# A change to a kernel

A Trainium2 kernel in raw Bass. Each change is traced through the code before it is run; then its result is given, and at the end why.

## The inputs

From the reference program:

~~~python
D_MODEL = 1024
BATCH = 1
SEQ = 256
DEPTH = 2
GRID_W = 64
CTX_LEN = 256
N_EVEN = (DEPTH + 1) // 2
N_ODD = DEPTH // 2
D_FF = 4 * D_MODEL
N_MOD = 6
EPS = 1e-6
F32 = jnp.float32
MLA_HEADS = 8
MLA_NOPE = 64
MLA_ROPE = 32
MLA_V = 64
MLA_QK = MLA_NOPE + MLA_ROPE
MLA_Q_RANK = 3 * D_MODEL // 8
MLA_KV_RANK = D_MODEL // 4
ROPE_THETA = 10000.0
Q_BLOCK = 128
GLA_HEADS = 4
GLA_DK = 64
GLA_DV = 128
GLA_GATE_RANK = 16
GLA_GATE_NORM = 16.0
GLA_CHUNK = 64
GDN_HEADS = 8
GDN_DK = 64
GDN_DV = 128
GDN_CONV = 3
GDN_CHUNK = 64
EVEN_SPLITS = (MLA_Q_RANK, MLA_KV_RANK, MLA_ROPE,
               GLA_HEADS * GLA_DK, GLA_HEADS * GLA_DK, GLA_HEADS * GLA_DV, GLA_HEADS * GLA_DV,
               2 * GLA_GATE_RANK)
EVEN_IN = 2240
MIX_WIDTH = MLA_HEADS * MLA_V + GLA_HEADS * GLA_DV
GDN_QKV = 2 * GDN_HEADS * GDN_DK + GDN_HEADS * GDN_DV
ODD_SPLITS = (GDN_QKV, GDN_HEADS * GDN_DV, 2 * GDN_HEADS, 2 * GDN_HEADS)
ODD_IN = 3104
GDN_WIDTH = GDN_HEADS * GDN_DV
ATT_HEADS = 8
def setup_inputs(seed=0):
    out = dict(first_inputs(seed))
    for name, value in second_inputs(seed + 1).items():
        if name != "x":
            out[name + "_2"] = value
    return out
def setup_inputs(seed=0):
    import zlib
    import numpy as np
    out = dict(_drawn_inputs(seed))
    spreads = {}
    factors = {'mla_q_norm': 8.0,
     'mla_kv_norm': 5.23,
     'gla_gate_bias': 3.865,
     'gla_o_norm': 3.458,
     'gdn_o_norm': 2.942,
     'conv_b_2': 25.657,
     'b_igate_2': 64.0,
     'attn_out_norm_2': 8.026,
     'mlstm_out_norm_2': 14.235}
    for name, (base, spread) in spreads.items():
        noise = np.random.default_rng([zlib.crc32(name.encode()), seed]).standard_normal(out[name].shape)
        drawn = base * np.exp(spread * noise) if base else spread * noise
        out[name] = jnp.asarray(drawn.astype(out[name].dtype))
    for name, factor in factors.items():
        out[name] = (out[name] * factor).astype(out[name].dtype)
    return out
~~~

## The kernel

This version passes the check below. Parts that the changes do not touch are left out, as marked.

~~~python
import math
from contextlib import ExitStack
import numpy as np
import concourse.bass as bass
from concourse import mybir
F32 = mybir.dt.float32
F32R = mybir.dt.float32r
I32 = mybir.dt.int32
U32 = mybir.dt.uint32
ALU = mybir.AluOpType
ACT = mybir.ActivationFunctionType
AX = mybir.AxisListType
ds = bass.ds
P = 128
D = 1024
KD = D // P
TL = 256
# ... lines 18 to 34 left out
N_MOD = 48
FIRST = 16
GROUP = 4
ROWS = 2
GDN_ORDER = [0, 2, 4, 6, 1, 3, 5, 7]
LEVELS = 6
def small_layout():
    common = [
        ("eps", 1), ("ident", P), ("ones", P), ("block64", P), ("tri_f", P), ("tri_b", P),
        ("ada_b", 2 * N_MOD), ("b_mod", 2 * N_MOD), ("norm1", 2 * KD), ("norm2", 2 * KD),
# ... lines 45 to 128 left out
def layout_small(x):
    out = np.zeros((P, SMALL_W), np.float32)
    def put(name, value):
        at, _, width = SMALL[name]
# ... lines 133 to 141 left out
    for name, key in (("ada_b", "ada_b"), ("b_mod", "b_mod_2"), ("norm1", "norm1_w"), ("norm2", "norm2_w"),
# ... lines 143 to 163 left out
def down_panels(w):
    n = w.shape[0] // PC
    return list(w.reshape(n, 2, P, D).transpose(0, 2, 1, 3).reshape(n, P, PANEL))
def layout_panels(x):
# ... lines 168 to 171 left out
    feat = np.concatenate([cq, ckv, np.zeros((D, 32), np.float32), glow, kpe, kpe, gq, gk, gg], axis=1)
# ... lines 173 to 190 left out
    ab = w[:, 3072:].reshape(D, 4, GDN_HEADS)[:, :, GDN_ORDER].reshape(KD, P, 32)
# ... lines 192 to 194 left out
    for l in range(2):
# ... lines 196 to 198 left out
        feat = tall(np.concatenate([cq, ki, ki, qm, km, ka, om, np.zeros((D, P), np.float32)], axis=1))
        small = np.concatenate([wi, im, fm, np.zeros((D, 16), np.float32)], axis=1)
# ... lines 201 to 212 left out
def layout_rows(x):
    return np.concatenate([w.T.reshape(N_MOD, P, D) for w in (*x["ada_w"], *x["w_mod_2"])])
def layout_conditions(x):
    c = np.stack([x["c"][0], x["c_ctx"].reshape(D), x["c_2"][0]])
    return np.ascontiguousarray(np.broadcast_to(c, (P, 3, D)))
# ... lines 218 to 225 left out
class Program:
    def __init__(self, nc, ctx, panels, rows, conditions, small, xin, pos, out):
        self.nc, self.ctx = nc, ctx
# ... lines 229 to 238 left out
        self.mod1 = [self.sb(f"mod1_{l}", [P, N_MOD, 2]) for l in range(2)]
        self.mod2 = [self.sb(f"mod2_{l}", [P, N_MOD, 1]) for l in range(2)]
# ... lines 241 to 247 left out
        self.slots = self.sb("mod_rows", [P, ROWS, D])
        self.cond = [self.sb(f"silu_condition_{v}", [P, D]) for v in range(2)]
# ... lines 250 to 256 left out
    def sb(self, name, shape, dt=F32, ctx=None):
        return (ctx or self.ctx).enter_context(self.nc.sbuf_tensor(name + self.suffix, shape, dt))
# ... lines 259 to 261 left out
        _, at, width = SMALL[name]
        return self.cst[:, at:at + width]
    def take(self, count, sem, per_panel, first=0):
        ms = list(range(self.m, self.m + count))
        self.m += count
        for j, m in enumerate(ms):
            self.ends[m] = (sem, first + per_panel * (j + 1))
        return ms
# ... lines 270 to 293 left out
    def presplit(self, count=2):
        @self.block.scalar
        def _(act):
            self.split_upto("act", act, self.m + count - 1)
        @self.block.vector
        def _(dve):
            self.split_upto("dve", dve, self.m + count - 1)
# ... lines 301 to 330 left out
        landed, ready = self.sem(f"{name}_landed"), self.sem(f"{name}_ready")
# ... lines 332 to 340 left out
    def first_modulation(self, name, ready, mod, bias, scope):
        nc, groups = self.nc, FIRST // GROUP
        buf = self.sb(f"{name}_rows", [P, FIRST, D], ctx=scope)
        junk = self.sb(f"{name}_junk", [P, 2, D], ctx=scope)
# ... lines 345 to 367 left out
    def row_work(self, name, groups, buffers, free, ready):
        nc, nb = self.nc, len(buffers)
        rows = [(at + i, g, nv, mod, col + i) for g, (at, count, nv, mod, col, _) in enumerate(groups)
                for i in range(count)]
        products = [sum(r[2] for r in rows[:i + 1]) for i in range(len(rows))]
        landed = [self.sem(f"{name}_rows_landed_{s}") for s in range(nb)]
        done = self.sem(f"{name}_row_products")
        out = [self.sem(f"{name}_modulation_ready_{g}") for g in range(len(groups))]
        taken = [0]
        @self.block.gpsimd
        def _(pool):
            for w in free:
                pool.wait_ge(*w)
            for i, (at, _, _, _, _) in enumerate(rows):
                if i >= nb:
                    pool.wait_ge(done, products[i - nb])
                pool.dma_start(buffers[i % nb], self.rows[at, :, :]).then_inc(landed[i % nb], 16)
        def take(dve, count):
            for i in range(taken[0], min(taken[0] + count, len(rows))):
                _, g, nv, mod, col = rows[i]
                if i == 0:
                    for w in ready:
                        dve.wait_ge(*w)
                dve.wait_ge(landed[i % nb], 16 * (i // nb + 1))
                row = buffers[i % nb]
                for v in range(nv):
                    before = products[i] - nv + v
                    if nv > 1 and before:
                        dve.wait_ge(done, before)
                    nc.vector.scalar_tensor_tensor(
                        row if v == nv - 1 else self.scratch[:], row, 1.0, self.cond[v][:], ALU.mult, ALU.mult,
                        accum_out=mod[:, col, v:v + 1]).then_inc(done, 1)
                if i + 1 == len(rows) or rows[i + 1][1] != g:
                    _, count_g, _, _, first, bias = groups[g]
                    dve.wait_ge(done, products[i])
                    part = mod[:, first:first + count_g, 0:nv]
                    nc.vector.tensor_tensor(part, part, spread(bias[:, first:first + count_g], 2, nv),
                                            ALU.add).then_inc(out[g], 1)
                taken[0] = i + 1
        return take, [[(sem, 1)] for sem in out]
# ... lines 408 to 416 left out
        sq_ready, summed, root_ready, ready = (
            self.sem(f"{name}_{s}") for s in ("squares_ready", "summed", "root_ready", "rstd_ready"))
# ... lines 419 to 456 left out
        h_ready, ready = self.sem(f"{name}_high_ready"), self.sem(f"{name}_split_ready")
# ... lines 458 to 469 left out
    def norm_modulate(self, name, weight, mod, nv, shift, scale, n, high, low, ready, bank=0, work=None,
# ... lines 471 to 473 left out
        with ExitStack() as tmp:
# ... lines 475 to 494 left out
            r, _, r_ready = self.rstd(tmp, name, x, ready, [list(range(KD))], n, D, self.c("ones"), bank, work,
# ... lines 496 to 523 left out
    def linear(self, name, panels, per_panel, nblocks, product, evac, x_ready, engines=("dve", "act"),
               banks=(0, 1, 2, 3), after=(), beside=None, rising=False, prior=None, info=None, carry=True, first_out=None):
# ... lines 526 to 528 left out
        ms = self.take(panels, done, per_panel)
# ... lines 530 to 539 left out
        def _(pe):
            for w in x_ready if not rising else []:
                pe.wait_ge(*w)
            for q in range(nblocks):
                m = ms[q // per_panel]
                if q % per_panel == 0:
                    if beside is not None:
                        beside("pe", pe, q // per_panel)
# ... lines 548 to 552 left out
                if rising and q == 0:
# ... lines 554 to 556 left out
        def take_out(which, eng):
            for w in after:
                eng.wait_ge(*w)
            for p, m in enumerate(ms):
                self.split_upto(which, eng, m + 1 if carry else min(m + 1, ms[-1]))
                if beside is not None:
                    beside(which, eng, p)
# ... lines 564 to 597 left out
    def copy_out(self, target):
        def evac(q, which, eng, bank):
            dst = target(q)
            src = bank[:, 0:dst.shape[-1]]
            if which == "act":
                return self.nc.scalar.activation(dst, src, ACT.Copy)
            return self.nc.vector.tensor_copy(dst, src)
        return evac
# ... lines 606 to 614 left out
    def feed_forward(self, name, chunks, gated, n, high, low, a_ready, y, y_free, beside=None):
# ... lines 616 to 621 left out
        up_done, down_done, r_ready, h_ready, hh_ready, hid_ready, y_ready = (
            self.sem(f"{name}_{s}") for s in ("up_products", "down_products", "activated", "hidden_ready",
                                              "hidden_high", "hidden_split", "added"))
# ... lines 625 to 631 left out
        for kind, c, u in kinds:
            if kind == "up":
                m_of[kind, c, u] = self.take(1, up_done, 1, c * ups + u)[0]
            else:
                m_of[kind, c, u] = self.take(1, down_done, signals, signals * c)[0]
# ... lines 637 to 665 left out
        def pe_down_kept(pe, cs, q=None):
# ... lines 667 to 670 left out
            for o in range(KD):
                last = self.product3(sums[:, o, :],
                                     lambda k: self.wh[:, m % 2, k * D + o * P:k * D + (o + 1) * P],
                                     lambda k: self.wl[:, m % 2, k * D + o * P:k * D + (o + 1) * P],
# ... lines 675 to 677 left out
        def pe_down_added(pe, cs, q=None):
# ... lines 679 to 682 left out
            for g in range(4):
                if cs > 0 or g >= 2:
                    pe.wait_ge(y_ready, c * 4 + (g - 1))
                for o in (2 * g, 2 * g + 1):
                    last = self.product3(ps[:, 4 + o % 4, 0:n],
                                         lambda k: self.wh[:, m % 2, k * D + o * P:k * D + (o + 1) * P],
                                         lambda k: self.wl[:, m % 2, k * D + o * P:k * D + (o + 1) * P],
# ... lines 690 to 741 left out
        def step(which, up, high_or_low, add, rows=lambda eng, point: None):
# ... lines 743 to 781 left out
        def _(dve):
# ... lines 783 to 788 left out
            if beside is None:
                turn(step("dve", dve_up, dve_low, add), dve)
            else:
                body = step("dve", dve_up, dve_low, add, beside)
# ... lines 793 to 802 left out
        nc, ready, half = self.nc, self.sem(f"{name}_added_to_x"), n // nv
# ... lines 804 to 816 left out
def whole_split(pr, scope, name, a, ready, n):
    nc = pr.nc
    pr.presplit()
    high = pr.sb(f"{name}_h", [P, KD, n], F32R, ctx=scope)
    low = pr.sb(f"{name}_l", [P, KD, n], F32R, ctx=scope)
# ... lines 822 to 839 left out
def even_mixer(pr, high, low, a_ready, mod, tmp_a, beside):
# ... lines 841 to 849 left out
    proj = pr.linear("even_in", 7, 2, 14, pr.features(high, low, N, KD, tall_offset),
                     pr.copy_out(target), a_ready, beside=beside, rising=True, info=in_info)
    vals = pr.linear("even_v", 2, 4, 8, pr.tokens(high, low, 4, PC, KD),
                     pr.copy_out(lambda q: gv[:, q % 4, (q // 4) * PC:(q // 4 + 1) * PC]), [], prior=in_info,
                     beside=lambda which, eng, p: beside(which, eng, p + 7))
    tmp_a.close()
    ready = proj + vals
# ... lines 857 to 1006 left out
        r, _, r_ready = pr.rstd(t, "gla_norm", gla, gla_ready, [[0], [1], [2], [3]], N, GLA_DV, c("ones"))
# ... lines 1008 to 1021 left out
def mla(pr, pa, y, ready):
    nc, ps, c = pr.nc, pr.ps, pr.c
    N = TA
    scope = ExitStack()
    qT = pr.sb("mla_q", [P, MLA_HEADS, N], ctx=scope)
    kT = pr.sb("mla_k", [P, MLA_HEADS, N], ctx=scope)
    v = pr.sb("mla_v", [P, 4, 512], ctx=scope)
    kr = pr.sb("mla_k_rope", [P, N], ctx=scope)
    with ExitStack() as t:
# ... lines 1031 to 1067 left out
        pr.after_mla = (k_full, 1)
# ... lines 1069 to 1082 left out
        v_ready = pr.linear("mla_uv", 1, 4, 4, pr.tokens(ckh, ckl, 4, 512, 2),
                            pr.copy_out(lambda q: v[:, q, :]), [], prior=k_info)
        ready = q_ready + k_ready + v_ready + [(k_full, 1)]
# ... lines 1086 to 1108 left out
    scope.close()
    return [(out, 4)]
def attention(pr, scope, name, ntasks, spec, scale, width, ready, mask=None):
    nc, ps, c = pr.nc, pr.ps, pr.c
    keys = max(spec(n)["keys"] for n in range(ntasks))
    prob = pr.sb(f"{name}_prob", [P, 2, keys], ctx=scope)
    prob_t = pr.sb(f"{name}_prob_t", [P, 2, keys], ctx=scope)
    stat = pr.sb(f"{name}_stat", [P, 4, ntasks], ctx=scope)
    logit = pr.sb(f"{name}_logits", [P, 2, keys], ctx=scope) if mask else None
# ... lines 1118 to 1193 left out
def odd_mixer(pr, mod, scope, norm_w, ready, beside):
# ... lines 1195 to 1197 left out
    y = pr.sb("odd_y", [P, H, TL], ctx=scope)
# ... lines 1199 to 1213 left out
    g_ready = pr.linear("odd_g", 4, 2, 8, pr.features(high, low, TL, KD, tall_offset),
                        pr.copy_out(lambda q: gate[:, q, :]), a_ready, info=g_info,
                        beside=lambda which, eng, p: beside(which, eng, 2))
    ab_ready = pr.linear("odd_ab_in", 1, 4, 4, pr.tokens(high, low, 4, 32, KD),
                         pr.copy_out(lambda q: ab[:, q, :]), [], prior=g_info, info=ab_info,
                         beside=lambda which, eng, p: beside(which, eng, 2))
# ... lines 1220 to 1236 left out
    def beside_v(which, eng, p):
        beside(which, eng, 3)
        if which == "act" and p:
            silu_of(eng, v_info, (2 * p - 2, 2 * p - 1), v_act)
    def beside_qk(which, eng, p):
        beside(which, eng, 3)
# ... lines 1243 to 1260 left out
    pr.linear("odd_v", 4, 2, 8, pr.features(high, low, N, KD, tall_offset), conv_out(8),
              [], engines=("dve",), prior=ab_info, info=v_info, beside=beside_v)
    pr.linear("odd_qk", 4, 2, 8, pr.features(high, low, N, KD, tall_offset), conv_out(0),
              [], engines=("dve",), prior=v_info, info=qk_info, beside=beside_qk, carry=False)
# ... lines 1265 to 1271 left out
        r, _, r_ready = pr.rstd(t, "odd_k", pre[:, 4:8, :], [(qk_act, 8)], [[0], [1], [2], [3]], N, 1, c("block64"))
# ... lines 1273 to 1278 left out
        r, _, r_ready = pr.rstd(t, "odd_q", pre[:, 0:4, 0:TL], [(normed, 1)], [[0], [1], [2], [3]], TL, 1,
                                c("block64"), bank=4)
# ... lines 1281 to 1376 left out
    w_t = [by_half(pr.slots[:, d, :]) for d in range(2)]
# ... lines 1378 to 1785 left out
    pr.after_rule = (u_done, 2 * STEPS)
# ... lines 1787 to 1796 left out
        r, _, r_ready = pr.rstd(t, "odd_norm", y[:], [(o_out, lats)], [[h] for h in range(H)],
                                TL, GDN_DV, c("ones"), meanwhile=gated)
# ... lines 1799 to 1814 left out
    angles_ready, ready = pr.sem("angles_ready"), pr.sem("rope_tables_ready")
# ... lines 1816 to 1839 left out
def post_add(pr, name, y, y_ready, mod, gate, weight, bank, squares=None, scaled=None):
    nc, ready, normed = pr.nc, pr.sem(f"{name}_added_to_x"), pr.sem(f"{name}_normed")
    scaled = y if scaled is None else scaled
    with ExitStack() as t:
        r, _, r_ready = pr.rstd(t, name, y, y_ready, [list(range(KD))], TL, D, pr.c("ones"), bank, squares)
# ... lines 1845 to 1860 left out
def hybrid_mixer(pr, l, mod, scope, cos, sin, pre_w, tables, qr):
# ... lines 1862 to 1864 left out
    high = high_y = pr.sb("mix_h", [P, KD, N], F32R, ctx=scope)
    low = low_y = pr.sb("mix_l", [P, KD, N], F32R, ctx=scope)
# ... lines 1867 to 1947 left out
    pr.linear("mix_in", 4, 2, 8, pr.features(high, low, N, KD, tall_offset), block_out(0), a_ready,
              engines=who[:8], rising=True, beside=beside_first, info=a_info, first_out=conv_first(0))
    pr.linear("mix_small_in", 1, 2, 2, pr.tokens(high, low, 2, 32, KD), pr.copy_out(lambda q: sm[:, q, :]), [],
# ... lines 1951 to 1959 left out
    pr.linear("mix_q_up", 1, 8, 8, pr.features(cq_h, cq_l, N, 2, lambda q, k: (q * 2 + k) * P),
              pr.copy_out(lambda q: qr[:, (q + 4) % 8, :]), [(cq_split, 1)], prior=sm_info, info=q_info,
              beside=beside_q)
# ... lines 1963 to 2006 left out
    vals = lambda dst: pr.copy_out(lambda q: dst[:, q % 2, (q // 2) * PC:(q // 2 + 1) * PC])
    pr.linear("mix_v_in", 2, 2, 4, pr.tokens(high, low, 2, PC, KD), vals(vt), [], engines=("act",),
              prior=q_info, info=vt_info, beside=beside_values)
# ... lines 2010 to 2104 left out
    pr.linear("mix_rest", 6, 2, 11, pr.features(high, low, N, KD, tall_offset), block_out(8), [],
              engines=who[8:], prior=vt_info, info=b_info, beside=beside_rest, first_out=conv_first(8))
# ... lines 2107 to 2133 left out
    pr.linear("mix_vm_in", 2, 2, 4, pr.tokens(high, low, 2, PC, KD), vals(vm), [], engines=("act",),
              prior=b_info, info=vm_info, beside=beside_last)
# ... lines 2136 to 2143 left out
    (s_done, logits_out, max_ready, p_ready, t_done, t_out, o_done, o_squared, o_rooted, o_summed, o_scaled,
     a_turned, m_turned, m_t_done, m_t_out, m_done, m_squared, m_summed, m_rooted, m_scaled, m_gated, y_high,
     y_split) = (pr.sem(f"mix_{x}") for x in (
# ... lines 2147 to 2149 left out
         "y_split"))
# ... lines 2151 to 2227 left out
    def _(act):
# ... lines 2229 to 2240 left out
        def squares(signal, count, dst, bank):
            act.wait_ge(*count)
# ... lines 2243 to 2269 left out
    def _(dve):
# ... lines 2271 to 2277 left out
                "p b (h n) -> p (b h) n", n=w), spread(amask[:, i, 0:w], 1, n), ALU.add))
            order = mx[:, i, lo:hi].rearrange("p (j r) -> p r j", r=2)
            neg = nmx[:, i, lo:hi]
            last = nc.vector.tensor_reduce(order, dst.rearrange("p (r j) n -> p r j n", r=2), AX.X, ALU.max)
            last.then_inc(logits_out, 1)
            dve.wait_ge(logits_out, g + 1)
            nc.vector.tensor_scalar(neg, mx[:, i, lo:hi], -ATT_D ** -0.5, None, ALU.mult).then_inc(max_ready, 1)
        def scale(ssum, inverse, out, root, dim, rooted, summed):
            ch.then(dve, nc.vector.scalar_tensor_tensor(out, ssum, 1.0 / dim, inverse, ALU.mult, ALU.mult))
            nc.vector.tensor_tensor(out, out, inverse, ALU.mult).then_inc(summed, 1)
            dve.wait_ge(rooted, 1)
            ch.then(dve, nc.vector.reciprocal(root, root))
        logits(0)
        logits(1)
        logits(2)
        dve.wait_ge(ml_scored, 8)
        ch.then(dve, nc.vector.scalar_tensor_tensor(den, den, -1.0, den, ALU.mult, ALU.max))
        dve.wait_ge(em_ready, 1)
        ch.then(dve, nc.vector.tensor_tensor(den, den, em, ALU.max))
        ch.then(dve, nc.vector.reciprocal(inv, den))
        pr.split_upto("dve", dve, pr.m)
        dve.wait_ge(m_squared, 2)
        ch.then(dve, nc.vector.tensor_reduce(ml_ss, hm_sq.rearrange("p i (h n) -> p i h n", n=P), AX.X, ALU.add))
        scale(ml_ss, inv, ml_t, ml_root, ML_D, m_rooted, m_summed)
        ch.then(dve, nc.vector.tensor_tensor(ml_f, ml_root, inv, ALU.mult))
        for i, bank in enumerate((7, 4)):
            nc.vector.tensor_tensor(hm[:, i, :].rearrange("p (h n) -> p h n", n=P),
                                    ps[:, bank, :].rearrange("p (h n) -> p h n", n=P),
                                    spread(ml_f[:, i], 2, P), ALU.mult).then_inc(m_scaled, 1)
        dve.wait_ge(p_ready, 16)
        ch.then(dve, nc.vector.reciprocal(inv_a, total))
        pr.split_upto("dve", dve, pr.m + 1)
        dve.wait_ge(om_sigmoid, 1)
        for b in range(4):
            dve.wait_ge(m_turned, 2 * (b // 2) + 2)
            nc.vector.scalar_tensor_tensor(ym[:, b, :], ps[:, (6, 7)[b // 2], (b % 2) * N:(b % 2 + 1) * N],
                                           c("mlstm_out")[:, 4 * l + b:4 * l + b + 1], pj[:, OM + b, :],
                                           ALU.mult, ALU.mult).then_inc(m_gated, 1)
        for b in range(4):
            dve.wait_ge(y_high, b + 1)
            nc.vector.tensor_tensor(low_y[:, 4 + b, :], ym[:, b, :], high_y[:, 4 + b, :].bitcast(F32),
                                    ALU.subtract).then_inc(y_split, 1)
        dve.wait_ge(o_squared, 2)
        ch.then(dve, nc.vector.tensor_reduce(ss, att_sq.rearrange("p i (h n) -> p i h n", n=64), AX.X, ALU.add))
        scale(ss, inv_a, t2, root_a, ATT_D, o_rooted, o_summed)
        ch.then(dve, nc.vector.tensor_tensor(f_a, root_a, inv_a, ALU.mult))
        for i, bank in enumerate((5, 0)):
            nc.vector.tensor_tensor(att_n[:, i, :].rearrange("p (h n) -> p h n", n=64),
                                    ps[:, bank, :].rearrange("p (h n) -> p h n", n=64),
                                    spread(f_a[:, i], 2, 64), ALU.mult).then_inc(o_scaled, 1)
        for b in range(4):
            dve.wait_ge(y_high, 4 + 2 * (b // 2) + 2)
            nc.vector.scalar_tensor_tensor(low_y[:, b, :], ps[:, (4, 5)[b // 2], (b % 2) * N:(b % 2 + 1) * N],
                                           c("attn_out")[:, 4 * l + b:4 * l + b + 1], high_y[:, b, :].bitcast(F32),
                                           ALU.mult, ALU.subtract).then_inc(y_split, 1)
    inner.close()
    return high_y, low_y, [(y_split, KD)]
def build(nc, panels, rows, conditions, small, xin, pos, out):
    with ExitStack() as ctx:
        pr = Program(nc, ctx, panels, rows, conditions, small, xin, pos, out)
        const_in, late_in, x_in = (pr.sem(f"{n}_landed") for n in ("constants", "later_constants", "x"))
        ends = [sum(len(p) for p in PLANS[:i + 1]) for i in range(len(PLANS))]
        ada_b = [pr.c("ada_b")[:, l * N_MOD:(l + 1) * N_MOD] for l in range(2)]
        b_mod = [pr.c("b_mod")[:, l * N_MOD:(l + 1) * N_MOD] for l in range(2)]
        norm = lambda name, l: pr.c(name)[:, l * KD:(l + 1) * KD]
        def mixer_out(name, y, ready, mod, nv, n, scope, mod_ready=()):
            with ExitStack() as t:
                high, low, y_split = whole_split(pr, t, name, y[:, :, 0:n], ready, n)
                got = pr.linear(name, 4, 2, 8, pr.features(high, low, n, KD, tall_offset),
                                pr.add_gated(mod, 16, nv, n), y_split, engines=("dve",), after=mod_ready, rising=True)
            scope.close()
            return got
        def mlp(l, mod, nv, n, ready, work, rows):
            with ExitStack() as t:
                take, outs = work(t)
                beside = lambda eng, point: take(eng, rows.get(point, 0))
                y = pr.sb(f"mlp{l}_y", [P, KD, n], ctx=t)
                high = pr.sb(f"mlp{l}_a_h", [P, KD, n], F32R, ctx=t)
                low = pr.sb(f"mlp{l}_a_l", [P, KD, n], F32R, ctx=t)
                a_ready = pr.norm_modulate(f"norm2_{l}", norm("norm2", l), mod, nv, 24, 32, n, high, low,
# ... lines 2358 to 2363 stand in the diff
            def _(sp):
                for w in ready:
                    sp.wait_ge(*w)
                sp.dma_start(out, src).then_inc(stored, 16)
                sp.wait_ge(stored, 16)
        pair = ExitStack()
        pr.scratch = pr.sb("mod_scratch", [P, D], ctx=pair)
        def layer0():
            mod = pr.mod1[0]
            silu_ready = pr.silu("c", pr.conditions[:, 0:2, :], pr.cond)
            first = ExitStack()
            load, mod_ready = pr.first_modulation("mod1_0a", silu_ready + [(const_in, 16)], mod, ada_b[0], first)
            @pr.block.sync
            def _(sp):
                load(sp, 0)
                sp.dma_start(pr.cst[:, 0:SMALL_FIRST], small[:, 0:SMALL_FIRST]).then_inc(const_in, 16)
                load(sp, 1)
                sp.dma_start(pr.xT[:], xin).then_inc(x_in, 16)
                load(sp, 2)
                load(sp, 3)
            first.close()
            pr.stream(ends[0])
            slots = [pr.slots[:, i, :] for i in range(ROWS)]
            take, (rest_ready,) = pr.row_work("mod1_0b", [(FIRST, 24, 2, mod, FIRST, ada_b[0])], slots, [], silu_ready)
            beside = lambda which, eng, p: take(eng, 3) if which == "dve" else None
            ab = ExitStack()
            pr.y = pr.sb("even_y", [P, KD, TA], ctx=ab)
            pr.pa = pr.sb("even_pa", [P, 6, TA], ctx=ab)
            pr.pb_scope = ExitStack()
            pr.pb = pr.sb("even_pb", [P, 8, TA], ctx=pr.pb_scope)
            pr.gv = pr.sb("even_gv", [P, 4, 512], ctx=pr.pb_scope)
            tmp_a = ExitStack()
            high = pr.sb("a0_h", [P, KD, TA], F32R, ctx=tmp_a)
            low = pr.sb("a0_l", [P, KD, TA], F32R, ctx=tmp_a)
            a_ready = pr.norm_modulate("norm1_0", norm("norm1", 0), mod, 2, 0, 8, TA, high, low,
                                       mod_ready + [(x_in, 16)], work=pr.y, scaled_x=pr.pb)
            ready = even_mixer(pr, high, low, a_ready, mod, tmp_a, beside)
            ready = mixer_out("even_out", pr.y, ready, mod, 2, TA, ab, rest_ready)
            rest = FIRST + 24
            groups = [(rest, N_MOD - rest, 2, mod, rest, ada_b[0]), (N_MOD, FIRST, 2, pr.mod1[1], 0, ada_b[1]),
                      (N_MOD + FIRST, N_MOD - FIRST, 1, pr.mod1[1], FIRST, ada_b[1])]
            mlp(0, mod, 2, TA, ready, lambda t: pr.row_work(
                "mod1_0c", groups, slots + [more[:] for more in [pr.sb(f"mod_rows_{i}", [P, D], ctx=t) for i in (2, 3)]],
                [ready[0]], rest_ready), {1: 4})
        def layer1():
            @pr.block.sync
            def _(sp):
                sp.dma_start(pr.cst[:, SMALL_SHARED:SMALL_SHARED + SMALL_W - SMALL_FIRST],
                             small[:, SMALL_FIRST:]).then_inc(late_in, 16)
            pr.stream(ends[1])
            mod = pr.mod1[1]
            silu_ready = pr.silu("c2", pr.conditions[:, 2:3, :], pr.cond[1:])
            pr.cond.reverse()
            slots = [pr.slots[:, i, :] for i in range(ROWS)]
            take, _ = pr.row_work("mod2_0a", [(2 * N_MOD, 34, 1, pr.mod2[0], 0, b_mod[0])], slots, [], silu_ready)
            beside = lambda which, eng, count: take(eng, count) if which == "dve" else None
            scope = ExitStack()
            y, ready = odd_mixer(pr, mod, scope, norm("norm1", 1), [(late_in, 16)], beside)
# ... lines 2422 to 2428 stand in the diff
                r, a, r_ready = pr.rstd(t, "final", x, lambda k: [(ready[0][0], k + 1)], [list(range(KD))], TL, D, pr.c("ones"))
                @pr.block.vector
                def _(dve):
                    for w in r_ready:
                        dve.wait_ge(*w)
                    pr.dve_chain.then(dve, nc.vector.tensor_tensor(x, x, r[:].broadcast_to([P, KD, TL]), ALU.mult))
                    nc.vector.tensor_tensor(x, x, spread(norm("final", 0), 2, TL), ALU.mult).then_inc(done, 1)
        def second(l):
# ... lines 2437 to 2448 stand in the diff
                    act.dma_start(pr.pos_sb[:], pos).then_inc(pos_in, 16)
                tables = lambda: rope_tables(pr, pos_in, pr.cos, pr.sin)
            with ExitStack() as t:
                out_y = pr.sb("mix_out", [P, KD, TL], ctx=t)
                high, low, y_split = hybrid_mixer(pr, l, mod, t, pr.cos, pr.sin, norm("mix_pre", l), tables, out_y)
# ... lines 2454 to 2472 stand in the diff
                store(ready, pr.xT[:, :, 0:TL])
        layers = [layer0, layer1, lambda: second(0), lambda: second(1)]
        for layer in layers:
            with nc.cleanup_on_exit():
                with nc.Block() as pr.block:
                    pr.layer_m = pr.m
                    layer()
            pair.close()
            if layer is layer1:
                pr.pos_sb = pr.sb("positions", [P, TL], I32)
                pr.cos, pr.sin = pr.sb("rope_cos", [P, TL]), pr.sb("rope_sin", [P, TL])
def kernel(**inputs):
    from concourse import bacc
    from concourse.bass_utils import run_bass_kernel_spmd
    x = {name: np.asarray(value) for name, value in inputs.items()}
    residual = np.concatenate([x["x"][0], x["ctx"][0]]).reshape(TA, KD, P).transpose(2, 1, 0)
    arrays = {
        "panels": layout_panels(x),
        "rows": layout_rows(x),
        "conditions": layout_conditions(x),
        "small": layout_small(x),
        "x_features": np.ascontiguousarray(residual),
        "positions": np.ascontiguousarray(np.broadcast_to(x["positions_2"], (P, TL))),
    }
    nc = bacc.Bacc("TRN2", target_bir_lowering=False, num_devices=1)
    args = [nc.dram_tensor(f"{n}_dram", a.shape, mybir.dt.from_np(a.dtype), kind="ExternalInput").ap()
            for n, a in arrays.items()]
    out = nc.dram_tensor("out_dram", (P, KD, TL), F32, kind="ExternalOutput").ap()
    build(nc, *args, out)
    got = run_bass_kernel_spmd(nc, [{f"{n}_dram": a for n, a in arrays.items()}], core_ids=[0])
    return got.results[0]["out_dram"].transpose(2, 1, 0).reshape(1, TL, D)
~~~

## The check

Each version is built for the chip and then run in the instruction-level simulator with its race detector on. The run must end, and the outputs must be finite and agree with the reference within bounds. A version can fail by a data race, a semaphore race, a deadlock, NaN or inf, wrong values, a read of memory that it has not written, or a refusal by the build. The simulator fills memory that was never written with NaN and refuses most reads of bytes that still belong to an earlier tile.

## Change 1, to the kernel above

~~~diff
--- before.py
+++ after.py
@@ -2358,6 +2358,8 @@
                                            lambda k: [(ready[0][0], k + 1)], bank=4, scaled_x=y)
                 y, y_ready = pr.feed_forward(f"mlp{l}", D_FF // 256, False, n, high, low, a_ready, y, [], beside)
                 return pr.add_feed_forward(f"mlp{l}", y, y_ready + (outs[0] if l == 0 else []), mod, 40, nv, n)
+        def more_slots(scope, count):
+            return [pr.sb(f"more_rows_{i}", [P, D], ctx=scope)[:] for i in range(count)]
         def store(ready, src):
             stored = pr.sem("out_stored")
             @pr.block.sync
@@ -2422,7 +2424,8 @@
             ready = mixer_out("odd_out", y, ready, mod, 1, TL, scope)
             ready = mlp(1, mod, 1, TL, ready, lambda t: pr.row_work(
                 "mod2_0b", [(2 * N_MOD + 34, 14, 1, pr.mod2[0], 34, b_mod[0]),
-                            (3 * N_MOD, 16, 1, pr.mod2[1], 0, b_mod[1])], slots, [pr.after_rule], []), {1: 1, 2: 1})
+                            (3 * N_MOD, 16, 1, pr.mod2[1], 0, b_mod[1])], slots + more_slots(t, 4), [pr.after_rule, ready[0]], []),
+                {1: 1, 2: 1})
             done = pr.sem("final_normed")
             with ExitStack() as t:
                 x = pr.xT[:, :, 0:TL]
@@ -2437,12 +2440,9 @@
             pr.suffix = f"_{l}"
             pr.stream(ends[2 + l])
             mod = pr.mod2[l]
-            take = lambda eng, count: None
             tables = lambda: []
             if l == 0:
                 slots = [pr.slots[:, i, :] for i in range(ROWS)]
-                take, _ = pr.row_work("mod2_next", [(3 * N_MOD + 16, N_MOD - 16, 1, pr.mod2[1], 16, b_mod[1])],
-                                      slots, [], [])
                 pos_in = pr.sem("positions_landed")
                 @pr.block.scalar
                 def _(act):
@@ -2454,19 +2454,21 @@
                 order = [4, 5, 6, 7, 0, 1, 2, 3]
                 ready = pr.linear("mix_out", 4, 2, 8,
                                   pr.features(high, low, TL, KD, tall_offset, order),
-                                  pr.copy_out(lambda q: out_y[:, q, :]), y_split, rising=True,
-                                  beside=lambda which, eng, p: take(eng, 1) if which == "dve" else None)
+                                  pr.copy_out(lambda q: out_y[:, q, :]), y_split, rising=True)
                 (act_out, _), (dve_out, _) = ready
                 added = post_add(pr, "mix_post", out_y[:], lambda k: [(act_out if k % 2 else dve_out, k // 2 + 1)],
                                  mod, 16, norm("mix_post", l), 4)
             with ExitStack() as t:
                 y = pr.sb("ffn_y", [P, KD, TL], ctx=t)
+                if l == 0:
+                    take, _ = pr.row_work("mod2_next", [(3 * N_MOD + 16, N_MOD - 16, 1, pr.mod2[1], 16, b_mod[1])],
+                                          slots + more_slots(t, 4), [(added[0][0], KD)], [])
                 high = pr.sb("ffn_a_h", [P, KD, TL], F32R, ctx=t)
                 low = pr.sb("ffn_a_l", [P, KD, TL], F32R, ctx=t)
                 a_ready = pr.norm_modulate("ffn_pre", norm("ffn_pre", l), mod, 1, 24, 32, TL, high, low,
                                            lambda k: [(added[0][0], k + 1)], bank=4, scaled_x=y)
                 sums, sums_ready = pr.feed_forward("ffn", FFN // 256, True, TL, high, low, a_ready, y, [],
-                                                   (lambda eng, point: take(eng, 1)) if l == 0 else None)
+                                                   (lambda eng, point: take(eng, 2 if point == 1 else 1)) if l == 0 else None)
                 ready = post_add(pr, "ffn_post", sums, sums_ready, mod, 40, norm("ffn_post", l), 0,
                                  pr.xT[:, :, TL:TA], scaled=y)
             if l == 1:
~~~

### Trace

1. Hunks in order.
 - `more_slots(scope, count)` allocates `[P, D]` F32 tiles `more_rows_i`, 4096 bytes per partition each.
 - Layer 1's `mod2_0b` goes from 2 buffers to 6. Its pool waits become `[pr.after_rule, ready[0]]`.
 - In `second(l)`, the default `take` and the early `mod2_next` are removed.
 - `mix_out` loses its `beside`.
 - `mod2_next` moves into the ffn scope after `ffn_y`, with 6 buffers and the wait `(added[0][0], KD)`.
 - The ffn hook takes 2 rows at point 1 and otherwise 1.

2. Can the ring in `row_work` work with 6 buffers? Here `nb = 6`, and `landed` becomes 6 semaphores, one per buffer.
 - Trips 0 to 5 issue at once after `free`.
 - Trip 6 waits `done >= products[0] = 1`, then writes buffer 0. DVE waits `landed[0] >= 16*(6//6+1) = 32`.
 - Trip 29, the last of layer 1's 14+16 rows, waits `products[23] = 24` and uses buffer 5. Its landed target is 16*5 = 80, and rows 5, 11, 17, 23 and 29 make exactly five DMAs.
 - For `mod2_next`, row 31 uses buffer 1, waits 26 products, and needs landed 96: rows 1, 7, 13, 19, 25 and 31.
 - Each buffer has one DMA in flight, because the next one waits for its product. The advice of one semaphore per in-flight slot (the Trainium skill, DMA: Bandwidth & Descriptors) is kept.

3. Are the product operands legal and initialised? With `nv = 1` the instruction writes `row` in place, so the closed `pr.scratch` is not used. `self.cond[0]` is the silu of `c2` after `pr.cond.reverse()`, written in layer 1. Slices with `[:]` match `pr.slots[:, i, :]` in shape. Every more_rows byte is loaded by DMA before DVE reads it.

4. Do all 32 rows of `mod2_next` get taken before `second(1)` reads `pr.mod2[1]`? `mix_out` gave one take for each of 4 panels, so the old ffn hook gave at least 28 if the passing version needed all of them. The new hook adds one take per visit of point 1. The loop over chunks and FFN's value are left out. In `mlp(1)`, `{1: 1, 2: 1}` over the 15 turns of its 16 chunks gives 30 takes for 30 rows, so point 1 is visited about once per chunk. Any FFN of at least 1280 gives four or more extra visits, which restores 32. The final group's bias add runs inside `take` when row 31 is done.

5. Is there a circular wait? In layer 1 the pool waits for `ready[0]`, the DVE additions of `odd_out`. Those precede every `mlp` take on DVE and need no row of `mod2_0b`. In `second(0)` the pool waits for `added` to reach 8, and DVE makes those additions in `post_add`, before any ffn take. The removed `mix_out` takes leave no DVE wait on a row before that. Pool work traced after the rows would now stand behind 26 products instead of 30, which is less. The same order of `row_work` before `norm_modulate` exists in `mlp(0)`. No cycle follows from the printed lines.

6. What memory do the extra slots reuse in `second(0)`? The closed scope held `mix_out`, `mix_h` and `mix_l`, 8 KiB each if N = TL. `ffn_y` is allocated before the slots, so it keeps its former address. The slots land about where `mix_h`/`mix_l` stood. `post_add` first runs `rstd` over all of `out_y`, which needs every `mix_out` product, so PE reads of those tiles end before any addition. Waiting for KD additions also covers `out_y` and the reads of `r`. The old slots `pr.slots` have no other printed user in this block.

7. The same question for layer 1: the slots come first, in `work(t)`, and `mlp1_y` moves up 16384 bytes. The slots' DMA writes wait for `ready[0]`. That semaphore comes from `engines=("dve",)`; its final value needs the last product of `odd_out`, so PE has finished with that projection's `high` and `low`. `pr.after_rule` still guards `pr.slots`, reused as `w_t`.

8. Could the moved `mlp1_y` hit something live? It is `scaled_x`, and the wait is per slice: `(ready[0][0], k + 1)`. If the odd scope held only `odd_y` (8 KiB), `odd_out_h` would lie at 8 to 16 KiB and `odd_out_l` at 16 to 24 KiB, where `mlp1_y` now sits. A write after addition 1 could then meet PE reads of later blocks. If DVE writes `scaled_x`, the write comes after DVE's own last `add_gated`, which waited for the last product, and the place is safe. If ScalarE writes it, the printed lines show only the per-slice wait. The writer's lines and the odd scope's full contents are left out, so this stays a possibility without a proof.

9. Correction to the scope of step 8: `mlp1_a_h` and `mlp1_a_l` also moved. Their final values need the full root-mean-square over all KD slices, hence all additions, so their new addresses are covered unless they double as work space. That detail is left out too. In `second(0)` they move up by the same 16 KiB, but behind a completed `mix_out`.

10. Space: in `mlp(0)`, two extra slots, `y`, high and low take 8+16+16+16 = 56 KiB. In `mlp(1)` the tiles take 16+8+8+8 = 40 KiB, and the ffn scope the same. The positions and rope tables add 3 KiB, against the 4 KiB scratch that was closed. Growth stays under an already passing peak for these tiles; the ffn internals are left out, at half the columns. Names are distinct, since layer 1 and `second(0)` differ in `pr.suffix`. Four more semaphores per block are not shown to reach the limit.

11. Weighing: ring counts, wait targets and row totals close, and no cycle appears. The riskiest new accesses are the DMA writes into reused memory, closed by `[pr.after_rule, ready[0]]` and `[(added[0][0], KD)]`. The remaining doubt is the shifted `mlp1_y` in layer 1, which would show as a data race. Nothing printed establishes that race, so a pass is the forecast.

Verdict before the run: it passes the check (chance of passing: 64 in 100).

### Result

The version passed the check. It also gave the right result on a Trainium2 chip.

## Why change 1 passed

A near version read memory that it had not written, or went out of bounds:

~~~text
RuntimeError: Attempt to read data for sbuf tensor mod2_1 (id: 14) accessed memory that's partially uninitialized
~~~

From that version to this one:

~~~diff
--- before.py
+++ after.py
@@ -2469,5 +2469,5 @@
                                            lambda k: [(added[0][0], k + 1)], bank=4, scaled_x=y)
                 sums, sums_ready = pr.feed_forward("ffn", FFN // 256, True, TL, high, low, a_ready, y, [],
-                                                   (lambda eng, point: take(eng, 1)) if l == 0 else None)
+                                                   (lambda eng, point: take(eng, 2 if point == 1 else 1)) if l == 0 else None)
                 ready = post_add(pr, "ffn_post", sums, sums_ready, mod, 40, norm("ffn_post", l), 0,
                                  pr.xT[:, :, TL:TA], scaled=y)
~~~

The easiest place to break is the row count of `mod2_next`. Its group has `N_MOD - 16` = 32 rows, and `take` handles at most the `count` it is given, so the calls must add up to 32. Otherwise the last columns of `pr.mod2[1]` are never written, and the bias `tensor_tensor`, which runs only behind `i + 1 == len(rows)`, is never issued.

The old kernel took one row at each of the 4 panels of `mix_out` and the rest in the ffn hook. The change traces `row_work` only after `mix_out`, so those 4 takes go. The near version kept `take(eng, 1)` in the hook, and its run reports `mod2_1` as "partially uninitialized": fewer than 32 rows were taken. With the old total, that likely puts the hook at 28 to 31 calls; its loop is not printed.

`take(eng, 2 if point == 1 else 1)` adds one row at each visit of point 1, and `min(..., len(rows))` makes surplus calls harmless. The deciding rule comes from the code: the takes must sum to the rows. The reused memory is guarded by `[pr.after_rule, ready[0]]` and `[(added[0][0], KD)]`; removing either was not run.

The trace in hindsight. The forecast was right. Step 4 decided it: 32 rows, 4 takes lost with `mix_out`, at least 28 left, and one more per visit of point 1. It did so without the hook's loop, so the number of visits was inferred from `mlp(1)`, where the 15 turns of 16 chunks and `{1: 1, 2: 1}` give 30 takes for 30 rows. The near version's message confirms that the single take falls short. Steps 8 and 9 left open the moved `mlp1_y`, `mlp1_a_h` and `mlp1_a_l`, whose writers are left out; the run reported no race there in the simulator. Step 10's space sum, partly on left-out tiles, is settled by the build. The final weighing named the reused memory as the riskiest place, while the near failure lay in the count.

To carry over. When a change moves or removes calls that each handle a fixed number of pieces of side work, add up what the remaining calls handle and compare it with the number of pieces before the result is read.
